# Splitting the first work unit of the Fox projection into two k-halves, with its own start-up loads, splits, matmuls and semaphores

A Trainium2 kernel in raw Bass, reviewed for correctness before it was run.

## The reference

~~~python
import jax, jax.numpy as jnp
from jax import lax
import numpy as np
D_MODEL = 2048
BATCH = 1
SEQ = 512
DEPTH = 2
DEC_BATCH = 1
DEC_SEQ = 64
PAST_LEN = 512
CHUNK = 64
Q_BLOCK = 128
N_A_LAYERS = DEPTH // 2
N_B_LAYERS = DEPTH - N_A_LAYERS
FOX_HEADS = 16
FOX_HEAD_DIM = D_MODEL // FOX_HEADS
FOX_WIDTH = FOX_HEADS * FOX_HEAD_DIM
FOX_IN = 4 * FOX_WIDTH + FOX_HEADS
FOX_FORGET_BIAS = 3.0
MLA_HEADS = 16
Q_LORA_RANK = 512
KV_LORA_RANK = 512
QK_NOPE_DIM = 128
QK_ROPE_DIM = 64
V_HEAD_DIM = 128
MLA_WIDTH = MLA_HEADS * V_HEAD_DIM
MLA_IN = Q_LORA_RANK + MLA_WIDTH
MLA_SCALE = (QK_NOPE_DIM + QK_ROPE_DIM) ** -0.5
FOX_SCALE = FOX_HEAD_DIM ** -0.5
ROPE_THETA = 10000.0
NORM_EPS = 1e-6
NEG_INF = -1e30
kernel_name = 'yoco_fox_mla_streaming_encoder'
def _rms_norm(x, g):
    xf = x.astype(jnp.float32)
    y = xf * lax.rsqrt(jnp.mean(xf * xf, axis=-1, keepdims=True) + NORM_EPS)
    return (y * g.astype(jnp.float32)).astype(x.dtype)
def _rope(x, pos):
    half = x.shape[-1] // 2
    inv = ROPE_THETA ** (-jnp.arange(half, dtype=jnp.float32) / half)
    ang = pos.astype(jnp.float32)[:, None] * inv[None, :]
    ang = ang.reshape((ang.shape[0],) + (1,) * (x.ndim - 3) + (half,))
    cos, sin = jnp.cos(ang), jnp.sin(ang)
    xf = x.astype(jnp.float32)
    x1, x2 = xf[..., :half], xf[..., half:]
    return jnp.concatenate([x1 * cos - x2 * sin, x2 * cos + x1 * sin], axis=-1).astype(x.dtype)
def _to_blocks(a, nb):
    return jnp.moveaxis(a.reshape((a.shape[0], nb, a.shape[1] // nb) + a.shape[2:]), 1, 0)
def _from_blocks(a):
    a = jnp.moveaxis(a, 0, 1)
    return a.reshape((a.shape[0], a.shape[1] * a.shape[2]) + a.shape[3:])
def _sweep_queries(block_fn, q_arrays, qpos, kv_arrays):
    T = qpos.shape[0]
    if T <= Q_BLOCK:
        return block_fn(*q_arrays, qpos, *kv_arrays)
    nb = T // Q_BLOCK
    blocked = tuple(_to_blocks(a, nb) for a in q_arrays)
    out = lax.map(lambda blk: block_fn(*blk[:-1], blk[-1], *kv_arrays),
                  blocked + (qpos.reshape(nb, Q_BLOCK),))
    return _from_blocks(out)
def _fox_block(q, fq, qpos, k, v, fk, kpos):
    logits = jnp.einsum('bqhd,bkhd->bhqk', q, k, preferred_element_type=jnp.float32) * FOX_SCALE
    decay = jnp.swapaxes(fq, 1, 2)[..., :, None] - jnp.swapaxes(fk, 1, 2)[..., None, :]
    mask = kpos[None, :] <= qpos[:, None]
    p = jax.nn.softmax(jnp.where(mask, logits + decay, NEG_INF), axis=-1)
    return jnp.einsum('bhqk,bkhd->bqhd', p.astype(v.dtype), v)
def _mla_block(qn, qr, qpos, kn, kr, v, kpos):
    logits = (jnp.einsum('bqhd,bkhd->bhqk', qn, kn, preferred_element_type=jnp.float32)
              + jnp.einsum('bqhr,bkr->bhqk', qr, kr, preferred_element_type=jnp.float32)) * MLA_SCALE
    mask = (kpos // CHUNK)[None, :] <= (qpos // CHUNK)[:, None]
    p = jax.nn.softmax(jnp.where(mask, logits, NEG_INF), axis=-1)
    return jnp.einsum('bhqk,bkhd->bqhd', p.astype(v.dtype), v)
def _fox_layer(x, past, g_norm, w_in, b_f, g_q, g_k, w_out):
    B, T, _ = x.shape
    h = _rms_norm(x, g_norm)
    proj = h @ w_in
    q, k, v, gate, f_logit = jnp.split(proj, [FOX_WIDTH, 2 * FOX_WIDTH, 3 * FOX_WIDTH, 4 * FOX_WIDTH], axis=-1)
    q = _rms_norm(q.reshape(B, T, FOX_HEADS, FOX_HEAD_DIM), g_q)
    k = _rms_norm(k.reshape(B, T, FOX_HEADS, FOX_HEAD_DIM), g_k)
    v = v.reshape(B, T, FOX_HEADS, FOX_HEAD_DIM)
    logf = jax.nn.log_sigmoid(f_logit.astype(jnp.float32) + b_f.astype(jnp.float32))
    if past is None:
        k_all, v_all, logf_all = k, v, logf
    else:
        pk, pv, plf = past
        k_all = jnp.concatenate([pk.astype(k.dtype), k], axis=1)
        v_all = jnp.concatenate([pv.astype(v.dtype), v], axis=1)
        logf_all = jnp.concatenate([plf.astype(jnp.float32), logf], axis=1)
    F = jnp.cumsum(logf_all, axis=1)
    P = k_all.shape[1] - T
    kpos = jnp.arange(P + T)
    qpos = P + jnp.arange(T)
    o = _sweep_queries(_fox_block, (q, F[:, P:]), qpos, (k_all, v_all, F, kpos))
    o = o.reshape(B, T, FOX_WIDTH) * jax.nn.silu(gate)
    return x + o @ w_out, (k, v, logf.astype(x.dtype))
def _shared_latent(x, pos, g_kv_in, w_dkv, g_ckv, g_krope):
    h = _rms_norm(x, g_kv_in)
    ck = h @ w_dkv
    c = _rms_norm(ck[..., :KV_LORA_RANK], g_ckv)
    kr = _rope(_rms_norm(ck[..., KV_LORA_RANK:], g_krope), pos)
    return c, kr
def _expand_latent(c, w_ukv, g_knope):
    kv = jnp.einsum('bsc,chd->bshd', c, w_ukv)
    kn = _rms_norm(kv[..., :QK_NOPE_DIM], g_knope)
    return kn, kv[..., QK_NOPE_DIM:]
def _mla_layer(x, qpos, kn, kr, v, kpos, g_norm, w_in, g_qa, w_uq, g_qn, g_qr, w_out):
    B, T, _ = x.shape
    h = _rms_norm(x, g_norm)
    proj = h @ w_in
    q_lat, gate = proj[..., :Q_LORA_RANK], proj[..., Q_LORA_RANK:]
    q = jnp.einsum('btc,chd->bthd', _rms_norm(q_lat, g_qa), w_uq)
    qn = _rms_norm(q[..., :QK_NOPE_DIM], g_qn)
    qr = _rope(_rms_norm(q[..., QK_NOPE_DIM:], g_qr), qpos)
    o = _sweep_queries(_mla_block, (qn, qr), qpos, (kn, kr, v, kpos))
    o = o.reshape(B, T, MLA_WIDTH) * jax.nn.silu(gate)
    return x + o @ w_out
def _trunk(x, past_fox, past_mla, fox_norm_g, fox_w_in, fox_b_f, fox_q_norm_g, fox_k_norm_g, fox_w_out,
           kv_norm_g, mla_w_dkv, mla_ckv_norm_g, mla_krope_norm_g, mla_w_ukv, mla_knope_norm_g,
           mla_norm_g, mla_w_in, mla_qa_norm_g, mla_w_uq, mla_qnope_norm_g, mla_qrope_norm_g, mla_w_out):
    T = x.shape[1]
    past_len = 0 if past_mla is None else past_mla[0].shape[1]
    pos = past_len + jnp.arange(T)
    fox_rows = []
    for layer in range(DEPTH):
        if layer < N_A_LAYERS:
            past = None if past_fox is None else (past_fox[0][layer], past_fox[1][layer], past_fox[2][layer])
            x, rows = _fox_layer(x, past, fox_norm_g[layer], fox_w_in[layer], fox_b_f[layer],
                                 fox_q_norm_g[layer], fox_k_norm_g[layer], fox_w_out[layer])
            fox_rows.append(rows)
        else:
            j = layer - N_A_LAYERS
            if j == 0:
                c_new, kr_new = _shared_latent(x, pos, kv_norm_g, mla_w_dkv, mla_ckv_norm_g, mla_krope_norm_g)
                if past_mla is None:
                    c_all, kr_all = c_new, kr_new
                else:
                    c_all = jnp.concatenate([past_mla[0].astype(c_new.dtype), c_new], axis=1)
                    kr_all = jnp.concatenate([past_mla[1].astype(kr_new.dtype), kr_new], axis=1)
                kn, v = _expand_latent(c_all, mla_w_ukv, mla_knope_norm_g)
                kpos = jnp.arange(c_all.shape[1])
            x = _mla_layer(x, pos, kn, kr_all, v, kpos, mla_norm_g[j], mla_w_in[j], mla_qa_norm_g[j],
                           mla_w_uq[j], mla_qnope_norm_g[j], mla_qrope_norm_g[j], mla_w_out[j])
    fox_k = jnp.stack([r[0] for r in fox_rows])
    fox_v = jnp.stack([r[1] for r in fox_rows])
    fox_logf = jnp.stack([r[2] for r in fox_rows])
    return x, fox_k, fox_v, fox_logf, c_new, kr_new
def setup_inputs(seed: int = 0) -> dict:
    key = jax.random.key(seed)
    ks = jax.random.split(key, 26)
    def nrm(k, shape, scale=1.0):
        return scale * jax.random.normal(k, shape, jnp.float32)
    def gain(k, shape):
        return 1.0 + 0.02 * nrm(k, shape)
    A, B = N_A_LAYERS, N_B_LAYERS
    return {
        'x_prompt': nrm(ks[0], (BATCH, SEQ, D_MODEL)),
        'x_sample': nrm(ks[1], (DEC_BATCH, DEC_SEQ, D_MODEL)),
        'cache_fox_k': nrm(ks[2], (A, DEC_BATCH, PAST_LEN, FOX_HEADS, FOX_HEAD_DIM)),
        'cache_fox_v': nrm(ks[3], (A, DEC_BATCH, PAST_LEN, FOX_HEADS, FOX_HEAD_DIM)),
        'cache_fox_logf': jax.nn.log_sigmoid(FOX_FORGET_BIAS + nrm(ks[4], (A, DEC_BATCH, PAST_LEN, FOX_HEADS))),
        'cache_mla_ckv': nrm(ks[5], (DEC_BATCH, PAST_LEN, KV_LORA_RANK)),
        'cache_mla_krope': nrm(ks[6], (DEC_BATCH, PAST_LEN, QK_ROPE_DIM)),
        'fox_norm_g': gain(ks[7], (A, D_MODEL)),
        'fox_w_in': nrm(ks[8], (A, D_MODEL, FOX_IN), D_MODEL ** -0.5),
        'fox_b_f': FOX_FORGET_BIAS + 0.5 * nrm(ks[9], (A, FOX_HEADS)),
        'fox_q_norm_g': gain(ks[10], (A, FOX_HEAD_DIM)),
        'fox_k_norm_g': gain(ks[11], (A, FOX_HEAD_DIM)),
        'fox_w_out': nrm(ks[12], (A, FOX_WIDTH, D_MODEL), FOX_WIDTH ** -0.5),
        'kv_norm_g': gain(ks[13], (D_MODEL,)),
        'mla_w_dkv': nrm(ks[14], (D_MODEL, KV_LORA_RANK + QK_ROPE_DIM), D_MODEL ** -0.5),
        'mla_ckv_norm_g': gain(ks[15], (KV_LORA_RANK,)),
        'mla_krope_norm_g': gain(ks[16], (QK_ROPE_DIM,)),
        'mla_w_ukv': nrm(ks[17], (KV_LORA_RANK, MLA_HEADS, QK_NOPE_DIM + V_HEAD_DIM), KV_LORA_RANK ** -0.5),
        'mla_knope_norm_g': gain(ks[18], (QK_NOPE_DIM,)),
        'mla_norm_g': gain(ks[19], (B, D_MODEL)),
        'mla_w_in': nrm(ks[20], (B, D_MODEL, MLA_IN), D_MODEL ** -0.5),
        'mla_qa_norm_g': gain(ks[21], (B, Q_LORA_RANK)),
        'mla_w_uq': nrm(ks[22], (B, Q_LORA_RANK, MLA_HEADS, QK_NOPE_DIM + QK_ROPE_DIM), Q_LORA_RANK ** -0.5),
        'mla_qnope_norm_g': gain(ks[23], (B, QK_NOPE_DIM)),
        'mla_qrope_norm_g': gain(ks[24], (B, QK_ROPE_DIM)),
        'mla_w_out': nrm(ks[25], (B, MLA_WIDTH, D_MODEL), MLA_WIDTH ** -0.5),
    }
def reference(x_prompt, x_sample, cache_fox_k, cache_fox_v, cache_fox_logf, cache_mla_ckv, cache_mla_krope,
              fox_norm_g, fox_w_in, fox_b_f, fox_q_norm_g, fox_k_norm_g, fox_w_out,
              kv_norm_g, mla_w_dkv, mla_ckv_norm_g, mla_krope_norm_g, mla_w_ukv, mla_knope_norm_g,
              mla_norm_g, mla_w_in, mla_qa_norm_g, mla_w_uq, mla_qnope_norm_g, mla_qrope_norm_g, mla_w_out):
    y_prompt, fk_p, fv_p, fl_p, ckv_p, kr_p = _trunk(
        x_prompt, None, None,
        fox_norm_g, fox_w_in, fox_b_f, fox_q_norm_g, fox_k_norm_g, fox_w_out,
        kv_norm_g, mla_w_dkv, mla_ckv_norm_g, mla_krope_norm_g, mla_w_ukv, mla_knope_norm_g,
        mla_norm_g, mla_w_in, mla_qa_norm_g, mla_w_uq, mla_qnope_norm_g, mla_qrope_norm_g, mla_w_out)
    y_sample, fk_s, fv_s, fl_s, ckv_s, kr_s = _trunk(
        x_sample, (cache_fox_k, cache_fox_v, cache_fox_logf), (cache_mla_ckv, cache_mla_krope),
        fox_norm_g, fox_w_in, fox_b_f, fox_q_norm_g, fox_k_norm_g, fox_w_out,
        kv_norm_g, mla_w_dkv, mla_ckv_norm_g, mla_krope_norm_g, mla_w_ukv, mla_knope_norm_g,
        mla_norm_g, mla_w_in, mla_qa_norm_g, mla_w_uq, mla_qnope_norm_g, mla_qrope_norm_g, mla_w_out)
    return (y_prompt, y_sample, fk_p, fv_p, fl_p, ckv_p, kr_p, fk_s, fv_s, fl_s, ckv_s, kr_s)
_drawn_inputs = setup_inputs
def setup_inputs(seed=0):
    import zlib
    import numpy as np
    out = dict(_drawn_inputs(seed))
    spreads = {}
    factors = {'cache_fox_logf': 4.756,
     'cache_mla_krope': 2.821,
     'fox_norm_g': 2.824,
     'fox_q_norm_g': 8.0,
     'kv_norm_g': 2.723,
     'mla_ckv_norm_g': 2.846,
     'mla_knope_norm_g': 8.0,
     'mla_norm_g': 8.0,
     'mla_qa_norm_g': 8.0,
     'mla_qnope_norm_g': 8.0,
     'mla_qrope_norm_g': 8.0}
    for name, (base, spread) in spreads.items():
        noise = np.random.default_rng([zlib.crc32(name.encode()), seed]).standard_normal(out[name].shape)
        drawn = base * np.exp(spread * noise) if base else spread * noise
        out[name] = __import__('jax').numpy.asarray(drawn.astype(out[name].dtype))
    for name, factor in factors.items():
        out[name] = (out[name] * factor).astype(out[name].dtype)
    return out
~~~

## The kernel before

This version passed the check below.

Parts that the change does not touch are left out, as marked.

~~~python
from contextlib import ExitStack
import numpy as np
import concourse.bass as bass
from concourse import mybir
F32 = mybir.dt.float32
F32R = mybir.dt.float32r
BF16 = mybir.dt.bfloat16
ALU = mybir.AluOpType
ACT = mybir.ActivationFunctionType
AX = mybir.AxisListType
P = 128
D_MODEL, SEQ, NEW, PAST = 2048, 512, 64, 512
HEADS, HD = 16, 128
LAT, ROPE = 512, 64
CHUNK = 64
EPS = 1e-6
FOX_SCALE = float(HD) ** -0.5
MLA_SCALE = float(HD + ROPE) ** -0.5
THETA = 10000.0
MASKED = -1e30
BIG = 3e38
NT = SEQ // P
TT = NT + 1
SM = NT
KT = D_MODEL // P
LT = LAT // P
UK = 2
RAW_FOX = 2
TIME = SEQ + PAST + NEW
SAMP = PAST + NEW
BR = HD + ROPE
# ... lines 32 to 53 left out
class Core:
    def __init__(self, nc, ctx, dram):
# ... lines 56 to 61 left out
        self.bank = [ctx.enter_context(nc.psum_tensor(f"bank{b}", [P, 512], F32)) for b in range(8)]
# ... lines 63 to 75 left out
    def sem(self, name, per=1, unit=1, credit=0, ahead=0):
        handle = self.nc.alloc_semaphore(name)
# ... lines 78 to 85 left out
    def release_old(self):
        for h in self.old:
            self.nc.release_semaphore(h)
class Gemm:
    def __init__(self, c, tag, src, steps_, units, kk, n, raw, act, gain, place, slots=2, wplace=None):
        self.slots = slots
        self.c, self.src, self.steps, self.units, self.kk, self.n, self.raws = c, src, steps_, units, kk, n, raw
# ... lines 93 to 104 left out
    def load(self, eng, h, u):
        self.w_lo.wait(eng, h, u - self.raws + 1)
        eng.dma_start(self.raw[u % self.raws][:], self.src[h, u]).then_inc(self.arrived[u % self.raws].sem, 16)
    def make_hi(self, eng, h, u):
        self.arrived[u % self.raws].wait(eng, h, u // self.raws + 1)
        self.used.wait(eng, h, u - self.slots + 1)
        raw, hi = self.raw[u % self.raws], self.whi[u % self.slots]
        if self.gain is None:
            op = eng.activation(hi[:], raw[:], ACT.Copy)
        else:
            for k in range(self.kk):
                K = u * self.kk + k
                op = eng.activation(hi[:, k, :], raw[:, k, :], ACT.Copy, scale=self.gain[:, K:K + 1])
        op.then_inc(self.w_hi.sem, 1)
    def make_lo(self, eng, h, u):
        self.w_hi.wait(eng, h, u + 1)
        raw, hi, lo = self.raw[u % self.raws], self.whi[u % self.slots], self.wlo[u % self.slots]
        hi32 = hi[:].bitcast(F32)
        if self.gain is None:
            op = eng.tensor_tensor(lo[:], raw[:], hi32, ALU.subtract)
        else:
            for k in range(self.kk):
                K = u * self.kk + k
                op = eng.scalar_tensor_tensor(lo[:, k, :], raw[:, k, :], self.gain[:, K:K + 1], hi32[:, k, :],
                                              ALU.mult, ALU.subtract)
        op.then_inc(self.w_lo.sem, 1)
    def multiply(self, eng, h, u, t):
        out = self.c.bank[t][:, 0:self.n]
        whi, wlo = self.whi[u % self.slots], self.wlo[u % self.slots]
        first, last = u == 0, u == self.units - 1
        for k in range(self.kk):
            K = u * self.kk + k
# ... lines 137 to 144 left out
        if t == SM:
            op.then_inc(self.used.sem, 1)
        elif last:
            op.then_inc(self.done.sem, 1)
def three(hi_a, lo_a, hi_b, lo_b):
    return [(hi_a, hi_b), (hi_a, lo_b), (lo_a, hi_b)]
class Transposer:
# ... lines 152 to 195 left out
    def dve(self, eng, part=slice(None)):
        for i, b, ks, s, _ in self.jobs()[part]:
            src, hi, lo = self.views(b, ks, s)
            eng.wait_ge(self.hi_out.sem, i + 1)
            eng.tensor_tensor(lo, src, hi.bitcast(F32), ALU.subtract).then_inc(self.lo_out.sem, 1)
class Front:
    AHEAD = {0: (1,), 6: (2, 3), 11: (4, 5), 16: (6, 7)}
    FORGET = {0: (0,), 1: (1,), 2: (2, 3), 3: (4, 5), 4: (6, 7)}
    UNITS = KT // UK
    def __init__(self, c, K, H, free_at):
        self.c, self.K = c, K
        self.hi, self.lo, self.smp = K.act
        self.xt = [c.at(f"a_xt{u}", [P, UK, SEQ + NEW], F32, c.Y + u * 4608) for u in range(self.UNITS)]
        place = c.packer(c.Y)
        self.fb, self.fbs = place("a_fb", [HEADS, SEQ]), place("a_fbs", [HEADS, 3, NEW])
        self.z, self.e = place("a_z", [HEADS, SEQ + NEW]), place("a_e", [HEADS, SEQ + NEW])
        self.one, self.F, self.nF = (place(f"a_{n}", [HEADS, TIME]) for n in ("one", "F", "nF"))
        place = c.packer(H.scratch)
        self.sq = [place(f"a_sq{i}", [P, UK, SEQ + NEW]) for i in range(2)]
        self.acc, self.sum = place("a_acc", [P, UK, SEQ + NEW]), place("a_sum", [P, SEQ + NEW])
        self.wf, self.wfs = place("a_wf", [P, KT, HEADS]), place("a_wfs", [P, KT, 48], F32R)
        self.rb = place("a_rb", [P, TT, HEADS])
        assert place.cur[0] <= H.scratch_end
        place = c.packer(free_at)
        self.lf = place("a_lf", [HEADS, TIME])
        self.ss, self.half = place("a_ss", [P, TT]), place("a_half", [P, TT])
        assert place.cur[0] <= K.base, (place.cur[0], K.base)
        s = c.sem
        self.gain_in, self.consts = s("a_gain_in"), s("a_consts")
        self.x_in = [s(f"a_x_in{u}") for u in range(self.UNITS)]
        self.x_hi, self.x_lo, self.squared, self.added = s("a_x_hi"), s("a_x_lo"), s("a_squared"), s("a_added")
        self.wf_in, self.wf_g, self.wf_hi, self.wf_lo = s("a_wf_in"), s("a_wf_g"), s("a_wf_hi"), s("a_wf_lo")
        self.zero, self.decay_out = s("a_zero"), s("a_decay_out")
        self.f_mm, self.f_mv, self.f_sum = s("a_f_mm"), s("a_f_mv"), s("a_f_sum")
        self.ss_mm, self.ss_out, self.root, self.rows = s("a_ss_mm"), s("a_ss_out"), s("a_root"), s("a_rows")
        self.row_mm, self.scaled = s("a_row_mm"), s("a_scaled")
        self.soft, self.logs, self.scan, self.f_neg, self.out = (s(f"a_{n}") for n in ("soft", "logs", "scan", "f_neg", "out"))
    def sp_start(self, sp, G):
        K, d = self.K, self.c.dram
        sp.dma_start(K.g_fox[:], d["g_fox"]).then_inc(self.gain_in.sem, 16)
        for u in range(self.UNITS):
            sp.dma_start(self.xt[u][:], d["xt"][u]).then_inc(self.x_in[u].sem, 16)
            if u < G.raws:
                G.load(sp, 0, u)
            if u == 1:
                sp.dma_start(self.wf[:], d["w_f"]).then_inc(self.wf_in.sem, 16)
        sp.dma_start(K.ident[:], d["ident"]).then_inc(self.consts.sem, 16)
        for dst, name in K.loads:
            sp.dma_start(dst[:], d[name]).then_inc(self.consts.sem, 16)
        sp.dma_start(self.lf[:, SEQ:SEQ + PAST], d["cache_logf"]).then_inc(self.consts.sem, 16)
        self.n_const = 16 * (2 + len(K.loads))
    def sp_end(self, sp):
        sp.wait_ge(self.f_neg.sem, 1)
        sp.dma_start(self.c.dram["decay"], self.nF[:]).then_inc(self.decay_out.sem, 16)
        sp.wait_ge(self.decay_out.sem, 16)
    def sp_logf(self, sp):
        sp.dma_start(self.c.dram["out_logf"][:, 0:SEQ], self.lf[:, 0:SEQ]).then_inc(self.out.sem, 16)
        sp.dma_start(self.c.dram["out_logf"][:, SEQ:], self.lf[:, SEQ + PAST:]).then_inc(self.out.sem, 16)
    def pool(self, pool):
        pool.memset(self.ss[:], 1.0).then_inc(self.zero.sem, 1)
        pool.memset(self.half[:], -0.5).then_inc(self.zero.sem, 1)
        pool.memset(self.wfs[:].bitcast(F32), 0.0).then_inc(self.zero.sem, 1)
        pool.wait_ge(self.added.sem, self.UNITS - 1)
        pool.wait_ge(self.zero.sem, 3)
        pool.memset(self.one[:], 1.0).then_inc(self.zero.sem, 1)
        pool.wait_ge(self.ss_out.sem, 2)
        pool.tensor_tensor(self.K.rstd0[:], self.ss[:], self.half[:], ALU.pow).then_inc(self.root.sem, 1)
    def act_x(self, act_, u):
        k = slice(u * UK, (u + 1) * UK)
        act_.wait_ge(self.x_in[u].sem, 16)
        act_.activation(self.hi[:, k, :], self.xt[u][:, :, 0:SEQ], ACT.Copy)
        act_.activation(self.smp[:, k, 0:NEW], self.xt[u][:, :, SEQ:], ACT.Copy).then_inc(self.x_hi.sem, 1)
    def act_square(self, act_, u):
        if u >= 2:
            act_.wait_ge(self.added.sem, max(u - 2, 1))
        act_.activation(self.sq[u % 2][:], self.xt[u][:], ACT.Square).then_inc(self.squared.sem, 1)
    def act_forget_weights(self, act_):
        act_.wait_ge(self.wf_g.sem, 1)
        act_.wait_ge(self.zero.sem, 3)
        act_.activation(self.wfs[:, :, 0:HEADS], self.wf[:], ACT.Copy).then_inc(self.wf_hi.sem, 1)
    def act_logits(self, act_):
        b = self.c.bank
        act_.wait_ge(self.f_mm.sem, 2)
        act_.activation(self.fb[:], b[5][32:32 + HEADS, :], ACT.Copy).then_inc(self.f_mv.sem, 1)
        act_.activation(self.fbs[:, 0, :], b[6][0:HEADS, NEW:2 * NEW], ACT.Copy).then_inc(self.f_mv.sem, 1)
        act_.activation(self.fbs[:, 1, :], b[6][32:32 + HEADS, 0:NEW], ACT.Copy).then_inc(self.f_mv.sem, 1)
        act_.activation(self.fbs[:, 2, :], b[6][32:32 + HEADS, NEW:2 * NEW], ACT.Copy).then_inc(self.f_mv.sem, 1)
    def act_soft(self, act_):
        act_.wait_ge(self.f_sum.sem, 6)
        act_.activation(self.e[:], self.e[:], ACT.Exp).then_inc(self.soft.sem, 1)
        act_.wait_ge(self.soft.sem, 1)
        act_.activation(self.e[:], self.e[:], ACT.Ln, bias=self.K.one_col[0:HEADS, :]).then_inc(self.soft.sem, 1)
    def dve_x(self, dve, u):
        k = slice(u * UK, (u + 1) * UK)
        dve.wait_ge(self.x_hi.sem, u + 1)
        dve.tensor_tensor(self.lo[:, k, :], self.xt[u][:, :, 0:SEQ], self.hi[:, k, :].bitcast(F32), ALU.subtract)
        dve.tensor_tensor(self.smp[:, k, NEW:2 * NEW], self.xt[u][:, :, SEQ:], self.smp[:, k, 0:NEW].bitcast(F32),
                          ALU.subtract).then_inc(self.x_lo.sem, 1)
    def dve_add(self, dve, u):
        dve.wait_ge(self.squared.sem, u + 1)
        if u == 1:
            dve.tensor_tensor(self.acc[:], self.sq[0][:], self.sq[1][:], ALU.add).then_inc(self.added.sem, 1)
        elif u > 1:
            dve.wait_ge(self.added.sem, u - 1)
            dve.tensor_tensor(self.acc[:], self.acc[:], self.sq[u % 2][:], ALU.add).then_inc(self.added.sem, 1)
        if u == self.UNITS - 1:
            dve.wait_ge(self.added.sem, u)
            dve.tensor_tensor(self.sum[:], self.acc[:, 0, :], self.acc[:, 1, :], ALU.add).then_inc(self.added.sem, 1)
    def dve_forget_weights(self, dve):
        gain = self.K.g_fox[:].rearrange("p (k o) -> p k o", o=1).broadcast_to([P, KT, HEADS])
        dve.wait_ge(self.wf_in.sem, 16)
        dve.tensor_tensor(self.wf[:], self.wf[:], gain, ALU.mult).then_inc(self.wf_g.sem, 1)
        dve.wait_ge(self.wf_hi.sem, 1)
        dve.tensor_tensor(self.wfs[:, :, 32:48], self.wf[:], self.wfs[:, :, 0:HEADS].bitcast(F32),
                          ALU.subtract).then_inc(self.wf_lo.sem, 1)
    def dve_mean_squares(self, dve):
        dve.wait_ge(self.ss_mm.sem, 1)
# ... lines 313 to 336 left out
        dve.wait_ge(self.consts.sem, self.n_const)
        dve.tensor_scalar(z[:], z[:], self.K.b_f[:, 0:1], None, ALU.add).then_inc(self.f_sum.sem, 1)
        dve.wait_ge(self.f_sum.sem, 5)
        dve.scalar_tensor_tensor(e[:], z[:], -1.0, z[:], ALU.mult, ALU.min).then_inc(self.f_sum.sem, 1)
    def dve_scan(self, dve):
        z, e, lf, F, one = self.z, self.e, self.lf, self.F, self.one
        dve.wait_ge(self.soft.sem, 2)
        dve.scalar_tensor_tensor(lf[:, 0:SEQ], z[:, 0:SEQ], 0.0, e[:, 0:SEQ], ALU.min, ALU.subtract).then_inc(self.logs.sem, 1)
        dve.scalar_tensor_tensor(lf[:, SEQ + PAST:], z[:, SEQ:], 0.0, e[:, SEQ:], ALU.min, ALU.subtract).then_inc(self.logs.sem, 1)
        dve.wait_ge(self.logs.sem, 2)
        dve.wait_ge(self.zero.sem, 4)
        dve.tensor_tensor_scan(F[:, 0:SEQ], one[:, 0:SEQ], lf[:, 0:SEQ], 0.0, ALU.mult, ALU.add).then_inc(self.scan.sem, 1)
        dve.tensor_tensor_scan(F[:, SEQ:], one[:, SEQ:], lf[:, SEQ:], 0.0, ALU.mult, ALU.add).then_inc(self.scan.sem, 1)
        dve.wait_ge(self.scan.sem, 2)
        dve.tensor_scalar(self.nF[:], F[:], -1.0, None, ALU.mult).then_inc(self.f_neg.sem, 1)
    def pe_forget(self, pe, u):
        b = self.c.bank
        pe.wait_ge(self.x_lo.sem, u + 1)
        pe.wait_ge(self.wf_lo.sem, 1)
        for k in range(u * UK, (u + 1) * UK):
            for i, a in enumerate((self.hi, self.lo)):
                op = pe.matmul(b[5][0:48, :], self.wfs[:, k, :], a[:, k, :], start=(k == 0 and i == 0),
                               stop=(k == KT - 1 and i == 1))
        if u == self.UNITS - 1:
            op.then_inc(self.f_mm.sem, 1)
        for k in range(u * UK, (u + 1) * UK):
            op = pe.matmul(b[6][0:48, 0:2 * NEW], self.wfs[:, k, :], self.smp[:, k, :], start=(k == 0), stop=(k == KT - 1))
        if u == self.UNITS - 1:
            op.then_inc(self.f_mm.sem, 1)
    def pe_sums(self, pe):
        pe.wait_ge(self.added.sem, self.UNITS)
        pe.wait_ge(self.gain_in.sem, 17)
        for t in range(TT):
            n = rows(t)
            op = pe.matmul(self.c.bank[7][0:n, t:t + 1], self.sum[:, t * P:t * P + n], self.K.one_col[:, :],
                           start=True, stop=True)
        op.then_inc(self.ss_mm.sem, 1)
    def pe_rows(self, pe):
        I = self.K.ident
        pe.wait_ge(self.rows.sem, 1)
        pe.wait_ge(self.consts.sem, self.n_const)
        pe.wait_ge(self.f_sum.sem, 4)
        for t in range(NT):
            pe.matmul(self.c.bank[7][0:HEADS, t * P:(t + 1) * P], self.rb[:, t, :], I[:, :], start=True, stop=True)
        pe.matmul(self.c.bank[6][0:HEADS, 3 * NEW:4 * NEW], self.rb[0:NEW, SM, :], I[0:NEW, 0:NEW],
                  start=True, stop=True).then_inc(self.row_mm.sem, 1)
class Consts:
    def __init__(self, c):
# ... lines 385 to 403 left out
class FoxHead:
    NAMES = ["new_qk", "q", "k", "s3", "s2", "s1", "s0", "sa", "sb", "p0", "p1", "p2", "p3", "pn", "g", "o", "on",
             "ont"]
    SLOTS = [9, 9, 9, 13, 15, 17, 19, 21, 22, 27, 27, 27, 30, 30, 30, 33, 35, 38]
    LAST = [10, 10, 10, 13, 15, 16, 17, 18, 19, 23, 23, 23, 26, 26, 26, 29, 30, 33]
    SPLITS = ["cache_k", "new_qk", "q", "k", "p0", "p1", "p2", "p3", "pn"]
# ... lines 410 to 513 left out
    def dve_split(self, eng, g, name):
        self.hi_done.wait(eng, g, self.SPLITS.index(name) + 1)
        if name == "cache_k":
            eng.tensor_tensor(self.nklo[:, 0:PAST], self.ck[:], self.nkhi[:, 0:PAST].bitcast(F32),
                              ALU.subtract).then_inc(self.ck_lo.sem, 1)
            return
        for src, hi, lo in self.split_views(name):
            op = eng.tensor_tensor(lo, src, hi.bitcast(F32), ALU.subtract)
        self.release(op, name)
    def act_take(self, eng, h, t, gemm):
        if t < SM:
            gemm.done.wait(eng, h, t + 1)
            eng.activation(self.raw[:, t, :, :], self.c.bank[t][:, :].rearrange("p (s d) -> p s d", s=4),
                           ACT.Copy, scale=self.K.rstd0[:, t:t + 1]).then_inc(self.took.sem, 1)
        else:
            gemm.used.wait(eng, h, gemm.units)
            eng.activation(self.raw[0:NEW, SM, :, :],
                           self.c.bank[SM][NEW:2 * NEW, :].rearrange("p (s d) -> p s d", s=4),
# ... lines 532 to 716 left out
def block_b(c, K, proj):
# ... lines 718 to 720 left out
    G = Gemm(c, "b", d["w_fox"], HEADS, KT // UK, UK, 512, RAW_FOX, act, K.g_fox, place)
    H = FoxHead(c, K, place)
    A = Front(c, K, H, place.cur[0])
    o_all = K.o_fox
    U, R = G.units, G.raws
    cached = "cache_k"
    zero = H.zero
    with nc.Block() as block:
        @block.sync
        def _(sp):
# ... lines 731 to 767 left out
            for u in range(proj.G.raws):
                G.w_lo.wait(sp, HEADS - 1, U - proj.G.raws + u + 1)
                proj.G.load(sp, 0, u)
            body(None, True, HEADS - 1)
# ... lines 772 to 803 left out
        def _(act_):
            def body(h, last, g):
                for s in range(5 * U):
# ... lines 807 to 824 left out
                    if h is not None and last and s == 5 * (U - 1):
                        G.used.wait(act_, h, U - 1)
                        proj.split_hi(act_, 0)
                    if h is None and (s == 0 or s > 10 and s % 5 == 1) and s // 5 + 1 < U - 1:
# ... lines 829 to 831 left out
                    if g is not None:
# ... lines 833 to 841 left out
                        for name, slot in H.slots[h is None].items():
                            if slot + 1 == s:
# ... lines 844 to 862 left out
                                if name == "ont" and h is None:
                                    H.wait_out_of(act_, g, name)
                                    proj.split_new_hi(act_, U - 1)
                                    proj.G.make_hi(act_, 1, 0)
                    if h is not None and s >= 5 * (U - 1) + 1:
                        t = s - 5 * (U - 1) - 1
                        if t == 0 and g is None:
                            act_.wait_ge(A.root.sem, 1)
                        if t == 0 and g is not None:
                            H.v_lo.wait(act_, g, 1)
                            H.gated.wait(act_, g, 1)
                            H.out.wait(act_, g, 4)
                        H.act_take(act_, h, t, G)
                if h is not None:
                    H.act_take(act_, h, SM, G)
            A.act_x(act_, 0)
            act_.wait_ge(A.gain_in.sem, 16)
            G.make_hi(act_, 0, 0)
            body(0, False, None)
            act_.wait_ge(zero.sem, 8)
            with act_.Fori(1, HEADS - 1) as h:
                body(h, False, h - 1)
            body(HEADS - 1, True, HEADS - 2)
            H.wait_out_of(act_, HEADS - 2, "ont")
            body(None, True, HEADS - 1)
        @block.vector
        def _(dve):
            for bank_free in H.free:
                bank_free.grant(dve)
            dve.memset(K.one_col[:], 1.0).then_inc(A.gain_in.sem, 1)
            def body(h, last, g):
                for s in range(5 * U):
                    if g is None:
                        for u in A.AHEAD.get(s, ()):
                            A.dve_x(dve, u)
                        if s == 26:
                            A.dve_mean_squares(dve)
                    if h is not None and (s == 0 or (s > 5 and s % 5 == 1)) and not (last and s // 5 == U - 1):
                        n = s // 5 + 1
                        G.make_lo(dve, h + n // U if n >= U else h, n % U)
                    if g is None:
                        for u in A.AHEAD.get(s, ()):
                            A.dve_add(dve, u)
                        if s == 0:
                            A.dve_forget_weights(dve)
# ... lines 908 to 919 left out
                    if g is not None:
# ... lines 921 to 931 left out
                        for name, slot in H.slots[h is None].items():
                            if slot + 1 == s:
# ... lines 934 to 937 left out
                                elif name == "o":
                                    H.dve_o(dve, g, o_all)
                                    if h is None:
                                        H.wait_out_of(dve, g, "o")
                                        dve.sem_inc(H.o_out.sem, 1)
                                        proj.split_rows_lo(dve, U - 1)
                                elif name == "on":
                                    H.dve_new_out(dve, g)
                                elif name == "ont" and h is None:
                                    proj.split_new_lo(dve, U - 1)
                                    proj.G.make_lo(dve, 1, 0)
                        if s == H.slots[h is None]["sb"] + 3:
                            H.dve_scale_gate(dve, g)
                if h is not None:
                    H.dve_take(dve, h)
            A.dve_x(dve, 0)
            dve.wait_ge(A.gain_in.sem, 17)
            G.make_lo(dve, 0, 0)
            body(0, False, None)
            dve.wait_ge(zero.sem, 8)
            with dve.Fori(1, HEADS - 1) as h:
                body(h, False, h - 1)
            body(HEADS - 1, True, HEADS - 2)
            body(None, True, HEADS - 1)
        @block.tensor
        def _(pe):
            def body(h, last, g):
                for s in range(5 * U):
                    u, t = s // 5, s % 5
                    if h is not None:
                        if t == 0:
                            G.w_lo.wait(pe, h, u + 1)
                        if u == 0 and g is not None:
                            if t < SM:
                                H.took.wait(pe, g, t + 1)
                            else:
                                H.took_smp.wait(pe, g, 1)
                        if g is None and t == 0:
                            pe.wait_ge(A.x_lo.sem, u + 1)
                        G.multiply(pe, h, u, t)
                        if g is None and t == SM:
                            for v in A.FORGET.get(u, ()):
                                A.pe_forget(pe, v)
                            if u == 4:
                                A.pe_sums(pe)
                        if g is None and (u, t) == (5, 2):
                            A.pe_rows(pe)
                    else:
                        if u == 0:
                            if t < SM:
                                H.took.wait(pe, g, t + 1)
                            else:
                                H.took_smp.wait(pe, g, 1)
                        proj.multiply(pe, u, t)
                    if g is not None:
                        for name, slot in H.slots[h is None].items():
# ... lines 994 to 1001 left out
class OutProj:
# ... lines 1003 to 1017 left out
    def split_hi(self, act_, u):
        hi, _, smp = self.act
        k = slice(u * UK, (u + 1) * UK)
        act_.activation(hi[:, k, :], self.o[:, k, 0:SEQ], ACT.Copy)
        act_.activation(smp[:, k, 0:NEW], self.o[:, k, SEQ:SEQ + NEW], ACT.Copy).then_inc(self.hi_o.sem, 1)
        self.G.make_hi(act_, 0, u)
    def split_rows_hi(self, act_, u):
# ... lines 1025 to 1029 left out
    def split_rows_lo(self, dve, u):
        hi, lo, _ = self.act
        k = slice(u * UK, (u + 1) * UK)
        dve.wait_ge(self.hi_o.sem, u + 1)
        dve.tensor_tensor(lo[:, k, :], self.o[:, k, 0:SEQ], hi[:, k, :].bitcast(F32), ALU.subtract).then_inc(self.lo_o.sem, 1)
    def split_new_lo(self, dve, u):
        smp = self.act[2]
        k = slice(u * UK, (u + 1) * UK)
        dve.wait_ge(self.hi_o.sem, u + 2)
        dve.tensor_tensor(smp[:, k, NEW:2 * NEW], self.o[:, k, SEQ:SEQ + NEW], smp[:, k, 0:NEW].bitcast(F32),
                          ALU.subtract).then_inc(self.lo_o.sem, 1)
    def split_lo(self, dve, u):
        hi, lo, smp = self.act
# ... lines 1043 to 1045 left out
        dve.tensor_tensor(smp[:, k, NEW:2 * NEW], self.o[:, k, SEQ:SEQ + NEW], smp[:, k, 0:NEW].bitcast(F32),
                          ALU.subtract).then_inc(self.lo_o.sem, 1)
        self.G.make_lo(dve, 0, u)
    def multiply(self, pe, u, t):
        if t == 0:
            self.G.w_lo.wait(pe, 0, u + 1)
            pe.wait_ge(self.lo_o.sem, u + 1)
        if t == SM and self.lead and u == self.G.units - 1:
# ... lines 1054 to 1061 left out
    def block(self):
        c, G, F, res, tmp = self.c, self.G, self.finish, self.res, self.tmp
        moved, summed, rows_out, res_in = self.moved, self.summed, self.rows_out, self.res_in
        U, N = G.units, G.steps
        left = [range(self.lead if n == 0 else 0, U) for n in range(N)]
        with c.nc.Block() as block:
# ... lines 1068 to 1095 left out
            def _(act_):
                for n in range(N):
# ... lines 1098 to 1109 left out
                    elif self.ahead:
                        self.ahead.make_hi(act_, 0, 0)
                    G.used.wait(act_, n, U)
                    if n:
                        rows_out.wait(act_, n - 1, TT)
# ... lines 1115 to 1142 left out
            def _(pe):
                for n in range(N):
                    for u in left[n]:
                        for t in range(TT):
# ... lines 1147 to 1149 left out
                            if t == 0:
                                G.w_lo.wait(pe, n, u + 1)
                            if u == 0:
                                rows_out.wait(pe, n - 1, t + 1)
# ... lines 1154 to 1157 left out
class FinishC:
# ... lines 1159 to 1177 left out
    def pool(self, pool):
# ... lines 1179 to 1181 left out
        K = self.K
# ... lines 1183 to 1211 left out
    BEHIND = {1: slice(15, 17), 2: slice(17, 19), 3: slice(19, 20)}
    EARLY = 7
# ... lines 1214 to 1225 left out
    def pe_tail(self, pe, ahead):
        for u in range(self.EARLY):
            ahead.w_lo.wait(pe, 0, u + 1)
            for t in range(TT):
                if u == 0:
# ... lines 1231 to 1276 left out
def rotate(eng, dst, x, cos, sin, tmp, wait_tmp, sig):
    H = ROPE // 2
# ... lines 1279 to 1287 left out
def block_de(c, K, S, fin, Gd, Gf):
# ... lines 1289 to 1299 left out
    U, N = KT // UK, HEADS // 2
# ... lines 1301 to 1310 left out
    M = 2 * TT
# ... lines 1312 to 1338 left out
    N_INIT = 10
# ... lines 1340 to 1388 left out
    with nc.Block() as block:
        @block.sync
        def _(sp):
# ... lines 1392 to 1397 left out
            for G, n in seq:
                for u in left(G, n):
# ... lines 1400 to 1420 left out
                    if (G, n, u) == (Ge, 6, 0):
                        Gm.w_lo.wait(sp, 4, U)
                        sp.dma_start(pc[:], d["cache_ckv"]).then_inc(pc_in.sem, 16)
            g_out.wait(sp, 3, 2)
# ... lines 1425 to 1430 left out
        def _(pool):
# ... lines 1432 to 1454 left out
            for i, (t, a) in enumerate(((S.cos, 0), (S.sin, H2), (S.cos, H2), (S.sin, 0))):
                gain = S.gqr[:, a:a + H2].rearrange("p (o d) -> p o d", o=1).broadcast_to([P, M, H2])
                pool.tensor_tensor(flat(tab[:, i, :, :, :]), flat(t[:]), gain, ALU.mult).then_inc(e_init.sem, 1)
            pool.wait_ge(e_init.sem, N_INIT)
            for g in range(N - 2):
# ... lines 1460 to 1463 left out
        def _(act_):
            def take(G, n):
                if G is Ge:
# ... lines 1467 to 1471 left out
                    for t in range(NT):
                        G.done.wait(act_, n, t + 1)
                        act_.activation(x[:, :, t, :], c.bank[t][:, 0:2 * BR].rearrange("p (h d) -> p h d", h=2),
                                        ACT.Copy).then_inc(e_took.sem, 1)
                    G.used.wait(act_, n, G.units)
                    act_.activation(x[0:NEW, :, SM, :], c.bank[SM][NEW:2 * NEW, 0:2 * BR].rearrange("p (h d) -> p h d", h=2),
                                    ACT.Copy).then_inc(e_took_lo.sem, 1)
                elif G is Gd or n == 0:
# ... lines 1480 to 1484 left out
                    for t in range(NT):
                        G.done.wait(act_, n, t + 1)
                        act_.activation(raw[:, t, a:a + w], c.bank[t][:, 0:w], ACT.Copy,
                                        scale=K.rstd1[:, t:t + 1]).then_inc(took.sem, 1)
                    G.used.wait(act_, n, U)
                    act_.activation(raw[0:NEW, SM, a:a + w], c.bank[SM][NEW:2 * NEW, 0:w], ACT.Copy).then_inc(took_lo.sem, 1)
                else:
# ... lines 1492 to 1494 left out
                    for t in range(NT):
                        G.done.wait(act_, n, t + 1)
                        act_.activation(gate[:, t, :], c.bank[t][:, :], ACT.Tanh,
                                        scale=K.half_rstd1[:, t:t + 1]).then_inc(th.sem, 1)
                    G.used.wait(act_, n, U)
                    if g:
                        gated.wait(act_, g - 1, TT)
                    act_.activation(lat_lo[:], c.bank[SM][NEW:2 * NEW, :], ACT.Copy).then_inc(g_lo.sem, 1)
                    g_sum.wait(act_, g, 1)
                    act_.activation(gate[0:NEW, SM, :], lat_lo[:], ACT.Tanh,
                                    scale=K.half_rstd1[0:NEW, SM:TT]).then_inc(th.sem, 1)
            for j, (G, n) in enumerate(seq):
                for u in left(G, n):
# ... lines 1508 to 1532 left out
                    if (G, n, u) == (Ge, 7, 3):
                        act_.wait_ge(pc_in.sem, 16)
                        Gm.used.wait(act_, 4, U)
                        act_.activation(S.pc[0][:], pc[:], ACT.Copy).then_inc(past_hi.sem, 1)
                nxt, m = seq[j + 1] if j + 1 < len(seq) else (Gf, 0)
# ... lines 1538 to 1542 left out
        def _(dve):
# ... lines 1544 to 1569 left out
            for j, (G, n) in enumerate(seq):
                for u in left(G, n):
# ... lines 1572 to 1588 left out
                    if (G, n, u) == (Gm, 0, 3):
# ... lines 1590 to 1594 left out
                        rotate(dve, kr[:, :, :], raw[:, :, LAT:], S.cos[:, 0, :, :], S.sin[:, 0, :, :],
                               [rt[:, i, :, :] for i in range(4)], lambda e: e.wait_ge(prods.sem, 1), prods).then_inc(kr_done.sem, 1)
                    if (G, n, u) == (Gm, 0, 4):
                        dve.wait_ge(init.sem, 3)
                        dve.wait_ge(past_hi.sem, 1)
                        dve.tensor_tensor(S.kr[1][0:ROPE, SEQ:SEQ + PAST], pkr[:], S.kr[0][0:ROPE, SEQ:SEQ + PAST].bitcast(F32),
                                          ALU.subtract).then_inc(past_lo.sem, 1)
                    if (G, n) == (Gm, 0) and u in halves:
                        Tc.dve(dve, halves[u])
                    if G is Gm and (n, u) in kr_at:
                        i, cols, src = kr_at[n, u]
                        dve.wait_ge(kr_hi.sem, i)
                        dve.tensor_tensor(S.kr[1][0:ROPE, cols], src, S.kr[0][0:ROPE, cols].bitcast(F32),
                                          ALU.subtract).then_inc(kr_lo.sem, 1)
                    if (G, n) == (Gm, 1) and u in halves:
                        Tq.dve(dve, halves[u])
# ... lines 1611 to 1616 left out
                    if (G, n, u) == (Ge, 7, 3):
                        dve.wait_ge(past_hi.sem, 2)
                        dve.tensor_tensor(S.pc[1][:], pc[:], S.pc[0][:].bitcast(F32), ALU.subtract).then_inc(past_lo.sem, 1)
                nxt, m = seq[j + 1] if j + 1 < len(seq) else (Gf, 0)
                for k in range(lead(nxt)):
# ... lines 1622 to 1627 left out
        def _(pe):
            for j, (G, n) in enumerate(seq):
                last, m = seq[j - 1] if j else (None, 0)
                for u in left(G, n):
                    G.w_lo.wait(pe, n, u + 1)
                    if (G, n, u) == (Ge, 0, 0):
                        pe.wait_ge(Tq.lo_out.sem, len(Tq.jobs()))
# ... lines 1635 to 1662 left out
class MlaHead:
    ORDER = ["kp", "T0", "T1", "s3", "ka", "T2", "s2", "new", "T3", "s1", "s0", "T8", "sa", "sb", "T4",
             "p3", "T5", "pn", "p2", "p1", "T6", "on", "p0", "g", "T7", "ont", "qn", "qr", "o"]
    NEXT = ("qn", "qr")
    FINAL = ["kp", (0, 0), (0, 1), "s3", "ka", (0, 2), "s2", "new", (0, 3), "s1", "s0", (0, 4), "sa", "sb", (1, 0), (1, 1),
             "p3", (1, 2), "pn", "p2", "p1", (1, 3), (1, 4), (2, 0), "on", "p0", (2, 1), "g", (2, 2), "ont", (2, 3), (2, 4),
             (3, 0), "o", *((u, t) for u in range(3, KT // UK) for t in range(TT) if (u, t) != (3, 0))]
    JOBS = [n for n in ORDER if n[0] != "T"]
    SPLITS = ["kp", "ka", "new", "p3", "pn", "p2", "p1", "p0", "qn", "qr"]
    HALF = [slice(0, NT), slice(NT, 2 * NT + 1)]
    KV = 2 * NT + 1
# ... lines 1674 to 1741 left out
    FROM = {**{f"s{i}": ("qn", "qr", "kp") for i in range(4)}, "sa": ("new", "ka"), "sb": ("new", "ka"),
# ... lines 1743 to 1782 left out
    def pe_tile(self, eng, h, tau, par):
        S, G = self.S, self.G
        whi, wlo = G.whi[par], G.wlo[par]
        bank = self.c.bank[tau // 2]
        if tau == 0:
            G.w_lo.wait(eng, h, 1)
        if tau % 2 == 0:
            self.v_lo.wait(eng, h, tau // 2 + 1 - TT)
# ... lines 1791 to 1804 left out
    def pe_job(self, eng, g, name, par):
# ... lines 1806 to 1811 left out
        I = K.ident
# ... lines 1813 to 1922 left out
    def act_weights(self, eng, h, par):
        G = self.G
        G.arrived[0].wait(eng, h, 1)
        if not isinstance(h, int) or h > 1:
            G.done.wait(eng, h - 2, NT)
        eng.activation(G.whi[par][:], G.raw[0][:], ACT.Copy).then_inc(G.w_hi.sem, 1)
    def dve_weights(self, eng, h, par):
        G = self.G
        G.w_hi.wait(eng, h, 1)
        eng.tensor_tensor(G.wlo[par][:], G.raw[0][:], G.whi[par][:].bitcast(F32), ALU.subtract).then_inc(G.w_lo.sem, 1)
    def value_views(self, b, par):
        if b == NT:
# ... lines 1935 to 1942 left out
    def dve_job(self, eng, g, name, dst):
# ... lines 1944 to 1959 left out
        elif name[0] == "s":
# ... lines 1961 to 1963 left out
            self.hidden.wait(eng, g, NT - i)
            eng.tensor_reduce(self.nm[:, i:i + 1], b[:, 0:(i + 1) * P], AX.X, ALU.max, negate=True).then_inc(self.negmax.sem, 1)
        elif name == "o":
            self.wait_ready(eng, g, name)
# ... lines 1968 to 2004 left out
    def dve_values(self, eng, h, b, par):
        self.v_hi.wait(eng, h, b + 1)
        src, hi, lo = self.value_views(b, par)
        eng.tensor_tensor(lo, src, hi.bitcast(F32), ALU.subtract).then_inc(self.v_lo.sem, 1)
def block_f(c, K, S, G, tail):
    nc, d = c.nc, c.dram
    o_all = c.at("o_mla", [HD, HEADS, SEQ + NEW], F32, c.X)
    xplace = c.packer(c.X + 36864)
    H = MlaHead(c, K, S, G, xplace)
# ... lines 2014 to 2022 left out
    LAST_TWO = (HEADS // 2 - 2, HEADS // 2 - 1)
    with nc.Block() as block:
        @block.sync
        def _(sp):
# ... lines 2027 to 2044 left out
            with sp.Fori(3, HEADS - 1) as h:
                G.load(sp, h + 1, 0)
                load_q(h)
                load_gate(h)
            G.w_lo.wait(sp, HEADS - 1, 1)
            for u in range(G2.raws):
                G2.load(sp, 0, u)
# ... lines 2052 to 2220 left out
def program(nc, dram):
    with ExitStack() as ctx:
        c = Core(nc, ctx, dram)
        K = Consts(c)
# ... lines 2225 to 2228 left out
        S = Shared(c)
# ... lines 2230 to 2237 left out
BACC = {"dynamic_dma_scratch_size": 1024}
# ... lines 2239 to 2284 left out
OUTS = {
# ... lines 2286 to 2292 left out
SCRATCH = {
# ... lines 2294 to 2301 left out
def kernel(**inputs):
# ... lines 2303 to 2306 left out
    dram = {n: nc.dram_tensor(n, list(v.shape), F32, kind="ExternalInput").ap() for n, v in arrays.items()}
    dram.update({n: nc.dram_tensor(n, s, F32, kind="ExternalOutput").ap() for n, s in OUTS.items()})
    dram.update({n: nc.dram_tensor(n, s, F32, kind="Internal").ap() for n, s in SCRATCH.items()})
# ... lines 2310 to 2319 left out
~~~

## The change

The change shortens the start of the Fox block, where TensorE waits for a whole 256-row unit of activations and weights to be loaded and split. The k=0 half of the first x unit and of the first weight unit is now loaded first. ScalarE and VectorE split it in pieces, and TensorE starts the hi·hi products of the four prompt tiles as soon as the first pieces exist, then runs the corrections and the k=1 half. The all-ones column gets its own semaphore, so `gain_in` now counts only the gain load.

~~~diff
--- before.py
+++ after.py
@@ -221,8 +221,10 @@
         self.ss, self.half = place("a_ss", [P, TT]), place("a_half", [P, TT])
         assert place.cur[0] <= K.base, (place.cur[0], K.base)
         s = c.sem
         self.gain_in, self.consts = s("a_gain_in"), s("a_consts")
+        self.first_x, self.first_w, self.first_hi, self.first_lo = (s(f"a_first_{n}") for n in ("x", "w", "hi", "lo"))
+        self.ones = s("a_ones")
         self.x_in = [s(f"a_x_in{u}") for u in range(self.UNITS)]
         self.x_hi, self.x_lo, self.squared, self.added = s("a_x_hi"), s("a_x_lo"), s("a_squared"), s("a_added")
         self.wf_in, self.wf_g, self.wf_hi, self.wf_lo = s("a_wf_in"), s("a_wf_g"), s("a_wf_hi"), s("a_wf_lo")
         self.zero, self.decay_out = s("a_zero"), s("a_decay_out")
@@ -231,10 +233,14 @@
         self.row_mm, self.scaled = s("a_row_mm"), s("a_scaled")
         self.soft, self.logs, self.scan, self.f_neg, self.out = (s(f"a_{n}") for n in ("soft", "logs", "scan", "f_neg", "out"))
     def sp_start(self, sp, G):
         K, d = self.K, self.c.dram
+        sp.dma_start(self.xt[0][:, 0, :], d["xt"][0][:, 0, :]).then_inc(self.first_x.sem, 16)
+        sp.dma_start(G.raw[0][:, 0, :], G.src[0, 0][:, 0, :]).then_inc(self.first_w.sem, 16)
         sp.dma_start(K.g_fox[:], d["g_fox"]).then_inc(self.gain_in.sem, 16)
-        for u in range(self.UNITS):
+        sp.dma_start(self.xt[0][:, 1, :], d["xt"][0][:, 1, :]).then_inc(self.x_in[0].sem, 16)
+        sp.dma_start(G.raw[0][:, 1, :], G.src[0, 0][:, 1, :]).then_inc(G.arrived[0].sem, 16)
+        for u in range(1, self.UNITS):
             sp.dma_start(self.xt[u][:], d["xt"][u]).then_inc(self.x_in[u].sem, 16)
             if u < G.raws:
                 G.load(sp, 0, u)
             if u == 1:
@@ -259,8 +265,19 @@
         pool.wait_ge(self.zero.sem, 3)
         pool.memset(self.one[:], 1.0).then_inc(self.zero.sem, 1)
         pool.wait_ge(self.ss_out.sem, 2)
         pool.tensor_tensor(self.K.rstd0[:], self.ss[:], self.half[:], ALU.pow).then_inc(self.root.sem, 1)
+    def act_first(self, act_, G):
+        act_.wait_ge(self.first_x.sem, 16)
+        act_.activation(self.hi[:, 0, :], self.xt[0][:, 0, 0:SEQ], ACT.Copy).then_inc(self.first_hi.sem, 1)
+        act_.wait_ge(self.first_w.sem, 16)
+        act_.wait_ge(self.gain_in.sem, 16)
+        act_.activation(G.whi[0][:, 0, :], G.raw[0][:, 0, :], ACT.Copy, scale=G.gain[:, 0:1]).then_inc(self.first_hi.sem, 1)
+        act_.wait_ge(self.x_in[0].sem, 16)
+        act_.activation(self.hi[:, 1, :], self.xt[0][:, 1, 0:SEQ], ACT.Copy)
+        act_.activation(self.smp[:, 0:UK, 0:NEW], self.xt[0][:, :, SEQ:], ACT.Copy).then_inc(self.x_hi.sem, 1)
+        G.arrived[0].wait(act_, 0, 1)
+        act_.activation(G.whi[0][:, 1, :], G.raw[0][:, 1, :], ACT.Copy, scale=G.gain[:, 1:2]).then_inc(G.w_hi.sem, 1)
     def act_x(self, act_, u):
         k = slice(u * UK, (u + 1) * UK)
         act_.wait_ge(self.x_in[u].sem, 16)
         act_.activation(self.hi[:, k, :], self.xt[u][:, :, 0:SEQ], ACT.Copy)
@@ -284,8 +301,22 @@
         act_.wait_ge(self.f_sum.sem, 6)
         act_.activation(self.e[:], self.e[:], ACT.Exp).then_inc(self.soft.sem, 1)
         act_.wait_ge(self.soft.sem, 1)
         act_.activation(self.e[:], self.e[:], ACT.Ln, bias=self.K.one_col[0:HEADS, :]).then_inc(self.soft.sem, 1)
+    def dve_first(self, dve, G):
+        x, hi32, whi32 = self.xt[0], self.hi[:].bitcast(F32), G.whi[0][:].bitcast(F32)
+        dve.wait_ge(self.first_hi.sem, 1)
+        dve.tensor_tensor(self.lo[:, 0, :], x[:, 0, 0:SEQ], hi32[:, 0, :], ALU.subtract)
+        dve.wait_ge(self.first_hi.sem, 2)
+        dve.scalar_tensor_tensor(G.wlo[0][:, 0, :], G.raw[0][:, 0, :], G.gain[:, 0:1], whi32[:, 0, :], ALU.mult,
+                                 ALU.subtract).then_inc(self.first_lo.sem, 1)
+        dve.wait_ge(self.x_hi.sem, 1)
+        dve.tensor_tensor(self.lo[:, 1, :], x[:, 1, 0:SEQ], hi32[:, 1, :], ALU.subtract)
+        dve.tensor_tensor(self.smp[:, 0:UK, NEW:2 * NEW], x[:, :, SEQ:], self.smp[:, 0:UK, 0:NEW].bitcast(F32),
+                          ALU.subtract).then_inc(self.x_lo.sem, 1)
+        G.w_hi.wait(dve, 0, 1)
+        dve.scalar_tensor_tensor(G.wlo[0][:, 1, :], G.raw[0][:, 1, :], G.gain[:, 1:2], whi32[:, 1, :], ALU.mult,
+                                 ALU.subtract).then_inc(G.w_lo.sem, 1)
     def dve_x(self, dve, u):
         k = slice(u * UK, (u + 1) * UK)
         dve.wait_ge(self.x_hi.sem, u + 1)
         dve.tensor_tensor(self.lo[:, k, :], self.xt[u][:, :, 0:SEQ], self.hi[:, k, :].bitcast(F32), ALU.subtract)
@@ -348,8 +379,27 @@
         dve.tensor_tensor_scan(F[:, 0:SEQ], one[:, 0:SEQ], lf[:, 0:SEQ], 0.0, ALU.mult, ALU.add).then_inc(self.scan.sem, 1)
         dve.tensor_tensor_scan(F[:, SEQ:], one[:, SEQ:], lf[:, SEQ:], 0.0, ALU.mult, ALU.add).then_inc(self.scan.sem, 1)
         dve.wait_ge(self.scan.sem, 2)
         dve.tensor_scalar(self.nF[:], F[:], -1.0, None, ALU.mult).then_inc(self.f_neg.sem, 1)
+    def pe_first(self, pe, G):
+        b, whi, wlo = self.c.bank, G.whi[0], G.wlo[0]
+        tile = lambda t: slice(t * P, (t + 1) * P)
+        pe.wait_ge(self.first_hi.sem, 2)
+        for t in range(NT):
+            pe.matmul(b[t][:, :], self.hi[:, 0, tile(t)], whi[:, 0, :], start=True, stop=False)
+        pe.wait_ge(self.first_lo.sem, 1)
+        for t in range(NT):
+            pe.matmul(b[t][:, :], self.hi[:, 0, tile(t)], wlo[:, 0, :], start=False, stop=False)
+            pe.matmul(b[t][:, :], self.lo[:, 0, tile(t)], whi[:, 0, :], start=False, stop=False)
+        pe.wait_ge(self.x_lo.sem, 1)
+        G.w_lo.wait(pe, 0, 1)
+        for t in range(NT):
+            for x, w in three(self.hi[:, 1, tile(t)], self.lo[:, 1, tile(t)], whi[:, 1, :], wlo[:, 1, :]):
+                pe.matmul(b[t][:, :], x, w, start=False, stop=False)
+        for k in range(UK):
+            pe.matmul(b[SM][:, :], self.smp[:, k, :], whi[:, k, :], start=(k == 0), stop=False)
+            op = pe.matmul(b[SM][:, :], self.smp[:, k, :], wlo[:, k, :], start=False, stop=False)
+        op.then_inc(G.used.sem, 1)
     def pe_forget(self, pe, u):
         b = self.c.bank
         pe.wait_ge(self.x_lo.sem, u + 1)
         pe.wait_ge(self.wf_lo.sem, 1)
@@ -364,9 +414,9 @@
         if u == self.UNITS - 1:
             op.then_inc(self.f_mm.sem, 1)
     def pe_sums(self, pe):
         pe.wait_ge(self.added.sem, self.UNITS)
-        pe.wait_ge(self.gain_in.sem, 17)
+        pe.wait_ge(self.ones.sem, 1)
         for t in range(TT):
             n = rows(t)
             op = pe.matmul(self.c.bank[7][0:n, t:t + 1], self.sum[:, t * P:t * P + n], self.K.one_col[:, :],
                            start=True, stop=True)
@@ -874,11 +924,9 @@
                             H.out.wait(act_, g, 4)
                         H.act_take(act_, h, t, G)
                 if h is not None:
                     H.act_take(act_, h, SM, G)
-            A.act_x(act_, 0)
-            act_.wait_ge(A.gain_in.sem, 16)
-            G.make_hi(act_, 0, 0)
+            A.act_first(act_, G)
             body(0, False, None)
             act_.wait_ge(zero.sem, 8)
             with act_.Fori(1, HEADS - 1) as h:
                 body(h, False, h - 1)
@@ -888,9 +936,9 @@
         @block.vector
         def _(dve):
             for bank_free in H.free:
                 bank_free.grant(dve)
-            dve.memset(K.one_col[:], 1.0).then_inc(A.gain_in.sem, 1)
+            dve.memset(K.one_col[:], 1.0).then_inc(A.ones.sem, 1)
             def body(h, last, g):
                 for s in range(5 * U):
                     if g is None:
                         for u in A.AHEAD.get(s, ()):
@@ -949,11 +997,10 @@
                         if s == H.slots[h is None]["sb"] + 3:
                             H.dve_scale_gate(dve, g)
                 if h is not None:
                     H.dve_take(dve, h)
-            A.dve_x(dve, 0)
-            dve.wait_ge(A.gain_in.sem, 17)
-            G.make_lo(dve, 0, 0)
+            dve.wait_ge(A.gain_in.sem, 16)
+            A.dve_first(dve, G)
             body(0, False, None)
             dve.wait_ge(zero.sem, 8)
             with dve.Fori(1, HEADS - 1) as h:
                 body(h, False, h - 1)
@@ -964,18 +1011,21 @@
             def body(h, last, g):
                 for s in range(5 * U):
                     u, t = s // 5, s % 5
                     if h is not None:
-                        if t == 0:
+                        if t == 0 and (g is not None or u):
                             G.w_lo.wait(pe, h, u + 1)
                         if u == 0 and g is not None:
                             if t < SM:
                                 H.took.wait(pe, g, t + 1)
                             else:
                                 H.took_smp.wait(pe, g, 1)
-                        if g is None and t == 0:
+                        if g is None and t == 0 and u:
                             pe.wait_ge(A.x_lo.sem, u + 1)
-                        G.multiply(pe, h, u, t)
+                        if g is not None or u:
+                            G.multiply(pe, h, u, t)
+                        elif t == 0:
+                            A.pe_first(pe, G)
                         if g is None and t == SM:
                             for v in A.FORGET.get(u, ()):
                                 A.pe_forget(pe, v)
                             if u == 4:
~~~

## The check

The check is the build for the chip, then a run in the instruction-level simulator with its race detector on. The run must end, and the outputs must be finite and agree with the reference within bounds. The ways it can end:

A. it passes
B. a data race: two accesses to the same memory (SBUF, PSUM or DRAM) that nothing orders, a PSUM bank conflict among them
C. a semaphore race: a wait that different increments can meet, or an increment or clear that is not ordered with a wait and can change what the wait sees
D. deadlock or hang: instructions wait on each other for ever, whether the build finds the cycle, the simulator stops, or the run times out
E. NaN or inf turns up in an output or on the way
F. wrong values: finite, but they differ from the reference by more than the check allows
G. a read of memory that was never written or still holds another tile's data, or an access out of bounds
H. the build refuses the kernel: no space, an operand or instruction that the hardware rules do not allow, or a check of the builder such as low-precision accumulation
I. the chip stops the program with an error

## The review, before the run

The riskiest part is the bookkeeping, because unit 0 of head 0 is now written by hand while units 1 to 7 and heads 1 to 15 keep the counted helpers.

**Counts on the shared semaphores.** For unit 0 the old path gave `x_in[0]` 16, `arrived[0]` 16 and `x_hi`, `x_lo`, `w_hi`, `w_lo` and `used` one each.
- The new path gives the same totals. The k=1 loads carry `x_in[0]` and `arrived[0]`. The last operations of `act_first`, `dve_first` and `pe_first` carry the others.
- `done` is not due at u=0. The loop now starts at `range(1, self.UNITS)`, and `G.load(sp, 0, 1)` still runs, so nothing is loaded twice.
- The dropped waits in `load` and `make_hi` had targets of -1 for u=0, so they ordered nothing.

**Data arrival.** Each half has its own semaphore: `first_x` and `first_w` for k=0, `x_in[0]` and `arrived[0]` for k=1. No wait can be filled by the other half's DMA. ScalarE waits on `first_x` before reading k=0 and on `x_in[0]` before the sample slice that reads both halves. By `act_square(0)` it has waited for both.

**VectorE.** `first_hi >= 1` covers `hi[:, 0, :]` and, through ScalarE's wait, the x load. `first_hi >= 2` covers `whi[:, 0, :]` and raw k=0. `x_hi >= 1` covers hi k=1 and the sample hi. `w_hi` covers whi and raw k=1. The gain is covered by `dve.wait_ge(A.gain_in.sem, 16)`. ScalarE alone increments `first_hi`, in order.

**TensorE.** hi·whi needs `first_hi` at 2. The two corrections need `first_lo`, whose increment follows the lo k=0 write on the same in-order engine. The existing `dve_x` relies on the same rule. k=1 and the sample wait on `x_lo` 1 and `w_lo` 1.

**Reuse.** `load(0, 2)` into raw[0] waits for `w_lo` 1, which follows every reader of both halves. `make_hi(0, 2)` waits for `used` 1, which sits on the very last matmul of `pe_first`. `a_fb` overlays `xt[0]` but is written after `f_mm` 2, which depends on `x_lo`, so the VectorE reads are finished.

**PSUM.** Banks 0 to 3 each get one `start=True`, then 2 + 3 matmuls without it. Bank 4 gets `start=(k == 0)` and then three more. The zero region described on the Trainium skill's "PSUM — Partial Sum Buffer" page is one bank, so interleaving four banks clears nobody's sums. Unit 1 continues with `first` false.

**Control flow.** With g None and u 0, `pe_first` runs only at t=0 and `multiply` is skipped for t=0 to 4. `pe_forget(0)` still runs at t=SM. Every other (g, u) takes the old route.

**Ones column.** `one_col` now signals `ones`, and `pe_sums` waits for it. The 17 targets visible before the change, in `pe_sums` and at VectorE's start, are both gone. ScalarE's bias use in `act_soft` is ordered by `f_sum` from VectorE, after the memset.

**Numerics.** The set is hi·hi, hi·lo and lo·hi per k, and for the sample both weight parts on the stacked hi/lo rows. That is the same arithmetic.

**Shapes.** hi, lo and whi slices are [128, 512] or [128, 128]. x slices are [128, 576] against the same DRAM slice. Concurrent writers and readers of one tensor touch disjoint k rows.

**Deadlock.** The first loads on SP are unconditional. ScalarE needs only them, VectorE needs them and ScalarE, and TensorE needs ScalarE and VectorE. There is no cycle.

**Least trust.** Five more semaphores are allocated while the Fox and projection objects hold theirs. The skill overview gives 256 per core, and the total is not visible here. My estimate for this block is roughly one hundred. A leftover wait for `gain_in` 17 in omitted lines would hang, but every use in the shown code of `Front` is converted.

A 91%, B 2%, C 1%, D 2%, E 0.5%, F 1%, G 0.5%, H 1.5%, I 0.5%

Forecast: A

## The result

The version passed the check. It also gave the right result on a Trainium2 chip.

## Which parts matter

Each of these was run through the same check:

- the change without its part at lines 892 to 955 (from `dve.memset(K.one_col[:], 1.0).then_inc(A.gain_in.sem, 1)`) of the kernel before: failed with a semaphore race ("SemaphoreRace: Activation (I-465) waits for semaphore $162 a_gain_in >= 16, which can be met by DVE (I-949) (incremented it to 1), SP (I-164) (incremented it to 17) and also by SP (I-164) (incremented it to 17): on hardware the wait may pass after either.")

## Why

**The semaphore of the gain load.** This is the one place that a run decides. ScalarE reads `K.g_fox` after `act_.wait_ge(self.gain_in.sem, 16)`. The change moves the VectorE memset to `A.ones`, so in the printed code the gain DMA is the only thing that increments `gain_in`, and 16 then means that this DMA is complete.

The run without the VectorE part kept `dve.memset(K.one_col[:], 1.0).then_inc(A.gain_in.sem, 1)` and failed: "a_gain_in >= 16, which can be met by DVE (I-949) (incremented it to 1), SP (I-164) (incremented it to 17)". The hazard is concrete. The Trainium skill's "DMA: Bandwidth & Descriptors" says that a DMA's 16 is a count of separate completions. With one from VectorE, 15 completions would already make 16, and ScalarE could scale weights with a gain that is not all there. VectorE's own old wait for 17 was exact, and ScalarE's 16 was the weak one.

The matching waits moved with it: `pe_sums` has `pe.wait_ge(self.ones.sem, 1)` and VectorE starts with `dve.wait_ge(A.gain_in.sem, 16)`.

**Half loads.** Each of the four half loads has a semaphore to itself at that point: `first_x`, `first_w`, `x_in[0]`, `arrived[0]`. Putting both x halves on `x_in[0]` and waiting for 16 would mix completions of two DMAs in the same way (not run).

**First products on TensorE.** `pe.wait_ge(self.first_hi.sem, 2)` covers x hi and weight hi for k=0, since only ScalarE increments it and in order. `pe.wait_ge(self.first_lo.sem, 1)` covers both low parts: the increment sits on the weight operation, which VectorE runs after the operation that writes `lo[:, 0, :]`. The old `dve_x` puts one increment on the second of two operations too. Waiting for `first_hi` 1 would have let a matmul read `whi[:, 0, :]` early (not run).

**Totals for the later units.** `x_hi`, `w_hi`, `x_lo`, `w_lo` and `used` each get exactly one increment for unit 0. `load` of unit 2 into `raw[0]` waits for `w_lo` 1, which follows both low weight writes on VectorE, and VectorE waited for both ScalarE reads. `make_hi` of unit 2 waits for `used` 1, which is on the last matmul of `pe_first`. An increment on a matmul ahead of the last one that reads `whi[0]` would have let ScalarE overwrite `whi[0]` while it was still read (not run).

**Accumulation.** In banks 0 to 3 only the k=0 hi·hi product has `start=True`; in bank SM it is `start=(k == 0)`. The four prompt groups are interleaved over four banks, so no start clears another group's bits. Unit 1 continues because `first` in `multiply` is false there.

**Skipped work.** For head 0, unit 0, `multiply` is not called for any t, and `pe_first` is called at t=0 only. `pe_first` issues three products per k for each prompt tile and two per k for the stacked sample rows. It interleaves the prompt banks; the lines of `multiply` that give the old order inside a bank are left out.

**Not settled.** The kernel before also had the memset and a wait for 16 on one semaphore, and passed. Why the detector reported it only with the new start is not shown. The gain load used to be issued ahead of the x load that ScalarE waits for first, and is now issued behind `first_x` and `first_w`, so ScalarE may reach the wait before it lands; that this is the reason is a guess. The left-out part also holds the switch to `dve_first`, so without it nothing would increment `first_lo` or `ones`, and TensorE would wait for ever; the race was reported first. No run isolates the memset line alone.

## On a chip

The version did run right on a Trainium2 chip, so the pass and the chip agree; how many runs that was is not shown. One right result does not by itself prove an ordering, since a wait that passes early can still find its data landed. For the gain load that ordering rests on the code: `gain_in` now has a single source in the printed lines.

## The review in hindsight

The forecast was right. What decided it was the count of unit 0 against the old helpers ("The new path gives the same totals"), together with following each wait of `act_first`, `dve_first` and `pe_first` to its producer.

One real weakness is the paragraph on the ones column. It checked that the new waits match and that the targets of 17 are gone, but did not say why the column needed its own semaphore. The lines show it: ScalarE waits for `gain_in` at 16 while VectorE's memset could add 1 to the same count. That is the very race the run with the VectorE part left out reports. The review named mixed completions for the half loads ("No wait can be filled by the other half's DMA") and could have asked the same of `gain_in`.

Its place of least trust, the number of semaphores, did no harm, and its other doubt, a leftover wait for 17, did not come true.

## What to carry to other kernels

When a wait for a DMA's 16 shares its semaphore with a compute increment, ask whether a mixture can reach the number before the DMA is complete; here 17, the sum of all the increments shown, was exact, and 16 was not. If it can, wait for the sum of all the increments, or give each source its own semaphore and move every wait that counted the sum. When a start-up unit is written by hand in place of a counted helper, check that it leaves the same total on every shared semaphore and that each increment sits after the last access it stands for.
